# A change to a kernel

A Trainium2 kernel in raw Bass. Each change is traced through the code before it is run; then its result is given, and at the end why.

## The inputs

From the reference program:

~~~python
D_MODEL = 1024
BATCH = 1
SEQ = 256
DEPTH = 2
HEAD_DIM = 64
ATT_WIDTH = D_MODEL // 2
ATT_HEADS = ATT_WIDTH // HEAD_DIM
SG_WIDTH = D_MODEL // 4
SG_GROUPS = 4
SG_GROUP_DIM = SG_WIDTH // SG_GROUPS
CONV_WIDTH = D_MODEL // 4
MIX_WIDTH = ATT_WIDTH + SG_WIDTH + CONV_WIDTH
Q_OFF = 0
K_OFF = Q_OFF + ATT_WIDTH
V_OFF = K_OFF + ATT_WIDTH
SGU_OFF = V_OFF + ATT_WIDTH
SGV_OFF = SGU_OFF + SG_WIDTH
CA_OFF = SGV_OFF + SG_WIDTH
CG_OFF = CA_OFF + CONV_WIDTH
IN_COLS = CG_OFF + CONV_WIDTH
MOBA_BLOCK = 256
MOBA_TOPK = 3
Q_CHUNK = 128
SG_CHUNK = 128
CONV_TAPS = 31
ROPE_THETA = 10000.0
N_EXPERTS = 16
N_EXPERT_GROUPS = 4
EXPERTS_PER_GROUP = N_EXPERTS // N_EXPERT_GROUPS
TOP_K = 2
D_EXPERT = D_MODEL // 2
LN_EPS = 1e-5
NEG = -1e30
DEEPNORM_ALPHA = (2.0 * DEPTH) ** 0.25
DEEPNORM_BETA = (8.0 * DEPTH) ** -0.25
kernel_name = "hymba_moba_gmlp_conformer_grouped_moe"
_drawn_inputs = setup_inputs
def setup_inputs(seed: int = 0) -> dict:
    key = jax.random.key(seed)
    ks = jax.random.split(key, 24)
    f32 = jnp.float32
    nrm = lambda k, shape, sc: jax.random.normal(k, shape, f32) * sc
    gain = lambda k, shape: 1.0 + 0.02 * jax.random.normal(k, shape, f32)
    return {
        "x": jax.random.normal(ks[0], (BATCH, SEQ, D_MODEL), f32),
        "ln_in_g": gain(ks[1], (D_MODEL,)),
        "ln_in_b": nrm(ks[2], (D_MODEL,), 0.02),
        "w_in": nrm(ks[3], (DEPTH, D_MODEL, IN_COLS), D_MODEL ** -0.5),
        "w_out": nrm(ks[4], (DEPTH, MIX_WIDTH, D_MODEL), MIX_WIDTH ** -0.5 * DEEPNORM_BETA),
        "sg_ln_g": gain(ks[5], (DEPTH, SG_WIDTH)),
        "sg_ln_b": nrm(ks[6], (DEPTH, SG_WIDTH), 0.02),
        "sg_w": nrm(ks[7], (DEPTH, SG_GROUPS, SG_CHUNK, SG_CHUNK), SG_CHUNK ** -0.5),
        "sg_b": gain(ks[8], (DEPTH, SG_GROUPS, SG_CHUNK)),
        "conv_w": nrm(ks[9], (DEPTH, CONV_TAPS, CONV_WIDTH), CONV_TAPS ** -0.5),
        "conv_b": nrm(ks[10], (DEPTH, CONV_WIDTH), 0.02),
        "conv_ln_g": gain(ks[11], (DEPTH, CONV_WIDTH)),
        "conv_ln_b": nrm(ks[12], (DEPTH, CONV_WIDTH), 0.02),
        "ln_mix_g": gain(ks[13], (DEPTH, D_MODEL)),
        "ln_mix_b": nrm(ks[14], (DEPTH, D_MODEL), 0.02),
        "w_router": nrm(ks[15], (D_MODEL, N_EXPERTS), D_MODEL ** -0.5),
        "router_bias": nrm(ks[16], (N_EXPERTS,), 0.01),
        "w_gate": nrm(ks[17], (DEPTH, N_EXPERTS, D_MODEL, D_EXPERT), D_MODEL ** -0.5),
        "w_up": nrm(ks[18], (DEPTH, N_EXPERTS, D_MODEL, D_EXPERT), D_MODEL ** -0.5),
        "w_down": nrm(ks[19], (DEPTH, N_EXPERTS, D_EXPERT, D_MODEL), D_EXPERT ** -0.5 * DEEPNORM_BETA),
        "ln_ffn_g": gain(ks[20], (DEPTH, D_MODEL)),
        "ln_ffn_b": nrm(ks[21], (DEPTH, D_MODEL), 0.02),
    }
def setup_inputs(seed=0):
    import zlib
    import numpy as np
    out = dict(_drawn_inputs(seed))
    spreads = {}
    factors = {'sg_ln_g': 14.596,
     'sg_ln_b': 17.202,
     'sg_b': 4.627,
     'conv_b': 3.012,
     'conv_ln_g': 4.413,
     'conv_ln_b': 8.0}
    for name, (base, spread) in spreads.items():
        noise = np.random.default_rng([zlib.crc32(name.encode()), seed]).standard_normal(out[name].shape)
        drawn = base * np.exp(spread * noise) if base else spread * noise
        out[name] = __import__('jax').numpy.asarray(drawn.astype(out[name].dtype))
    for name, factor in factors.items():
        out[name] = (out[name] * factor).astype(out[name].dtype)
    return out
~~~

## The kernel

This version passes the check below. Parts that the changes do not touch are left out, as marked.

~~~python
import math
from contextlib import ExitStack
import numpy as np
import concourse.bass as bass
from concourse import mybir
ALU = mybir.AluOpType
ACT = mybir.ActivationFunctionType
AX_X = mybir.AxisListType.X
AX_XY = mybir.AxisListType.XY
F32 = mybir.dt.float32
BF16 = mybir.dt.bfloat16
I32 = mybir.dt.int32
F32R = mybir.dt.float32r
P = 128
SEQ = 256
TB = SEQ // P
D = 1024
KC = D // P
DEPTH = 2
HD = 64
HEADS = 8
ATT = HEADS * HD
SG = 256
GROUPS = 4
CV = 256
CB = CV // P
TAPS = 31
PAD = TAPS - 1
EXPERTS = 16
EGROUPS = 4
PER_GROUP = EXPERTS // EGROUPS
DE = 512
FC = DE // P
PAIRS = EXPERTS // 2
SLOTS = 64
ROUNDS = SEQ // SLOTS
EPS = 1e-5
NEG = -1e30
ALPHA = (2.0 * DEPTH) ** 0.25
SCALE = HD ** -0.5
BANK = 512
STRIP = 32
UNIT = 4096
RING = 9
MORE_RING = 8
SLABS = 5 + 2
PAIR_UNITS = 6
LAYER_UNITS = SLABS + PAIR_UNITS * PAIRS
SLAB_COLS = [2048, 0, 512, 1536, 1024]
GROUP = 4
TURNS = GROUP * PAIR_UNITS // MORE_RING
ITERS = PAIRS // GROUP
assert GROUP * PAIR_UNITS % MORE_RING == 0
KEEP_START, KEEP_ROUTER, KEEP_SLOTS, KEEP_TURN = 14, 18, 6, 12
GATHER_BANKS = (0, 1, 4, 6)
COMB_BANKS, LAST_COMB_BANKS = (7, 4, 7, 4), (7, 4, 2, 3)
TURNED = 4 * TB
TR_ACT, TR_DVE = TURNED + 3, TURNED + 1
T_WRT = 0
T_COS = T_WRT + KC * STRIP
T_SIN, T_IOTA, T_TIE, T_ID, T_FOLD = T_COS + 64, T_COS + 128, T_COS + 192, T_COS + 208, T_COS + 336
COL_NORMS = 2 * DEPTH
T_COL = T_FOLD + EXPERTS
T_TAPS = T_COL + COL_NORMS * 2 * KC
T_SGB = T_TAPS + CB * (DEPTH * TAPS + DEPTH)
T_BIAS = T_SGB + DEPTH * GROUPS
T_COLS = T_BIAS + EXPERTS
ROUTER_COLS = DEPTH * KC * STRIP
OUT_CHUNKS = [4, 5, 6, 7, 0, 1, 2, 3]
SPLITS = 6
SPLITS_AHEAD = 3
IN_AHEAD = (9, 15)
V_SPLIT = (KC // 2, KC)
IN_CHUNKS = tuple(3 * KC + v for v in V_SPLIT)
IN_DONE = (0, IN_CHUNKS[0], sum(IN_CHUNKS))
LN_TILES = 4 * TB
# ... lines 77 to 90 left out
    cols = t[:, T_COL:T_TAPS].reshape(P, COL_NORMS, 2, KC)
# ... lines 92 to 103 left out
def order_table():
    r = np.arange(P)
    t = np.zeros((P, 3 * P), np.float32)
    t[:, 0:P] = r[:, None] < r[None, :]
    t[:, 2 * P:3 * P] = np.where(r[None, :] > r[:, None], np.float32(NEG), np.float32(0))
    return t
# ... lines 110 to 125 left out
def trunk(nc, x, units, small_cols, order_cols, ln_rows, branch_rows, sgw_cols, out):
    with ExitStack() as ctx:
        def sb(name, shape, dt=F32):
            return ctx.enter_context(nc.sbuf_tensor(name, [P] + shape, dt))
        def sem(name):
            return ctx.enter_context(nc.semaphore(name))
        bank = [ctx.enter_context(nc.psum_tensor(f"bank{i}", [P, BANK], F32)) for i in range(8)]
# ... lines 133 to 186 left out
        slot = sb("slot", [TB, EXPERTS])
# ... lines 188 to 203 left out
        orders = area_b[:, 0:3 * P]
# ... lines 205 to 229 left out
        xe = nc.alloc_sbuf_tensor_at("xe", [P, KC, GROUP * P], F32, offset=xT_at)
        pick = nc.alloc_sbuf_tensor_at("pick", [P, TB, GROUP * P], F32R, offset=area_a_at + 8192)
        back = nc.alloc_sbuf_tensor_at("back", [P, TB, P], F32R, offset=area_b_at + 1024)
        n_hi = nc.alloc_sbuf_tensor_at("n_hi", [P, TB, D], F32R, offset=uv_at)
        n_lo = nc.alloc_sbuf_tensor_at("n_lo", [P, TB, D], F32R, offset=uv_at + 4 * TB * D)
# ... lines 235 to 237 left out
        iota = loaded[:, T_IOTA:T_IOTA + SLOTS]
# ... lines 239 to 313 left out
        class Pass:
            def __init__(self, name, used_sem, landed_sems, unit0, used0, pair0, rounds):
                self.ring = RING if name == "main" else MORE_RING
                self.unit0 = unit0
                self.load0 = unit0
                self.used0 = used0
                self.pair0 = pair0
                self.main = name == "main"
                self.rounds = rounds
                self.used = used_sem
                self.landed = landed_sems
        def moe_sems(name):
            return {k: sem(f"{name}_{k}") for k in (
                "pick", "pick_w", "gathered", "xe", "pick_t", "back", "slot_gate", "silu", "hid", "hid_t", "hidT",
                "gate_done", "y_hi", "y_lo", "comb", "added", "stats")}
        main_sems = moe_sems("moe")
        passes = []
        for l in range(DEPTH):
            m = Pass("main", used, landed, l * LAYER_UNITS + SLABS, l * LAYER_UNITS + SLABS, l * PAIRS, 1)
            m.s = main_sems
            more_used = sem(f"more{l}_used")
            more_landed = [sem(f"more{l}_landed{i}") for i in range(MORE_RING)]
            o = Pass("more", more_used, more_landed, 0, MORE_RING, 0, ROUNDS - 1)
            o.s = moe_sems(f"more{l}")
            o.s["renumber"] = sem(f"more{l}_renumber")
            passes.append((m, o))
        def unit_at(n):
            return ring[:, n % RING, :]
        def wait_unit(pe, n):
            pe.wait_ge(landed[n % RING], 16 * (n // RING + 1))
        def bcast_row(ap1d, n):
            return ap1d.rearrange("(a n) -> a n", a=1).to_broadcast([P, n])
        block = ctx.enter_context(nc.Block())
        @block.sync
        def _(sp):
# ... lines 349 to 351 left out
            def load_slab(l, i, n):
                if n >= RING:
                    sp.wait_ge(used, n - RING + 1)
                src = units[l, i]
                if n == 0:
                    sp.dma_start(unit_at(n)[:, 0:UNIT // 2], src[:, 0:UNIT // 2]).then_inc(first_half_in, 16)
                    sp.dma_start(unit_at(n)[:, UNIT // 2:], src[:, UNIT // 2:]).then_inc(landed[0], 16)
                else:
                    sp.dma_start(unit_at(n), src).then_inc(landed[n % RING], 16)
            def load_pairs(l, ps, pairs, rnd, it):
                for j in range(pairs):
                    for u in range(PAIR_UNITS):
# ... lines 364 to 372 left out
                        else:
                            src = units[l, bass.ds(it * (GROUP * PAIR_UNITS) + (SLABS + k), 1)].rearrange("o p n -> p (o n)")
                        sp.dma_start(ring[:, at, :], src).then_inc(ps.landed[at], 16)
            for l in range(DEPTH):
                main, more = passes[l]
# ... lines 378 to 387 left out
                with sp.If(n > SLOTS):
                    sp.wait_ge(used, (l + 1) * LAYER_UNITS)
                    sp.sem_inc(more.used, MORE_RING)
                    with sp.Fori(0, ROUNDS - 1) as rnd:
                        with sp.Fori(0, ITERS) as it:
                            load_pairs(l, more, GROUP, rnd, it)
                    sp.wait_ge(more.used, MORE_RING + (ROUNDS - 1) * PAIRS * PAIR_UNITS)
            sp.wait_ge(result_ready, 1)
            sp.dma_start(out[0, 0:P, :], h[:, 0, :]).then_inc(out_done, 16)
# ... lines 397 to 402 left out
        def _(pe):
            def keep_clock(at, n):
                for _ in range(n):
                    pe.matmul(bank[at][:, :], ones_bf[:, :], ones_bf[:, :].unsqueeze(1).to_broadcast([P, 4, P]),
                              start=True, stop=True)
            def turn(src, b):
                for half in range(2):
                    dst = bank[2 * b + half]
                    for c in range(4):
                        mm = pe.transpose(dst[:, c * P:(c + 1) * P], src[:, b, (4 * half + c) * P:(4 * half + c + 1) * P], ident)
                    mm.then_inc(tr_pe, 1)
            def sum_strips():
                for n in range(DEPTH):
                    for c in range(KC):
                        q = c % 4 * STRIP
                        mm = pe.matmul(bank[5][q:q + STRIP, 2 * n:2 * n + 2], w_rt[:, c, :], col_par[:, 2 * n + 1, :, c],
                                       start=c < 4, stop=c >= 4)
                mm.then_inc(shift_pe, 1)
            def sum_rows():
                pe.wait_ge(shift_copied, 1)
                for n in range(DEPTH):
                    for i in range(2):
                        at = (2 * n + i) * EXPERTS
                        mm = pe.matmul(bank[7][:, at:at + EXPERTS], strip_sums[:, n, i:i + 1].to_broadcast([P, P]), fold,
                                       start=True, stop=True)
                mm.then_inc(shift_pe, 1)
            def wait_xT(l, b):
                pe.wait_ge(tr_act, TR_ACT * l + TURNED + 2 + b)
                if b == TB - 1:
                    pe.wait_ge(tr_dve, TR_DVE * (l + 1))
# ... lines 433 to 446 left out
            def in_product(l, i, b):
# ... lines 448 to 454 left out
                else:
# ... lines 456 to 462 left out
                    for k, (x, w) in enumerate(((xi_hi[l], w_hi), (xi_lo[l], w_hi), (xi_hi[l], w_lo))):
                        mm = pe.matmul(dst[:, :], x[:, c, b * P:(b + 1) * P], w,
                                       start=c == 0 and k == 0, stop=c == KC - 1 and k == 2)
                        if b == TB - 1 and k == 1:
                            mm.then_inc(in_chunk_used, 1)
                if last:
                    mm.then_inc(used, 1)
                return mm
            def experts(l, ps, pairs, rnd, it):
                s = ps.s
                pairs_before = rnd * PAIRS + it * GROUP
                groups_before = rnd * ITERS + it
                def nth(name, j, k=1, per=1):
                    pe.wait_ge(s[name], pairs_before * per + ((ps.pair0 + j) * per + k))
                def nth_group(name, g, k, per):
                    pe.wait_ge(s[name], groups_before * per + ((ps.pair0 // GROUP + g) * per + k))
                def landed_unit(k):
                    at = (ps.unit0 + k) % ps.ring
                    turns = rnd * (ITERS * TURNS * 16) + it * (TURNS * 16)
                    pe.wait_ge(ps.landed[at], turns + 16 * ((ps.load0 + k) // ps.ring + 1))
                    return ring[:, at, :]
                def first_gather(part):
                    for b in range(TB):
                        nth_group("pick", 0, b + 1, TB)
                        pe.wait_ge(n_hi_ready if part is n_hi else n_lo_ready, TB * l + b + 1)
                        for c in range(4):
                            mm = pe.matmul(bank[GATHER_BANKS[c]][:, :], part[:, b, c * P:(c + 1) * P], pick[:, b, :],
                                           start=b == 0 and part is n_hi, stop=b == TB - 1 and part is n_lo)
                            if b == TB - 1 and part is n_lo:
                                mm.then_inc(s["gathered"], 1)
                def gather(g, chunks):
                    for c in chunks:
                        if c >= 2:
                            nth_group("xe", g, c - 1, KC)
                        elif c == 0 and g:
                            nth("back", GROUP * g - 1)
                            nth("slot_gate", GROUP * g - 1)
                        for b in range(TB):
                            if c == 0:
                                nth_group("pick", g, b + 1, TB)
                            for part in (n_hi, n_lo):
                                mm = pe.matmul(bank[c % 2][:, :], part[:, b, c * P:(c + 1) * P], pick[:, b, :],
                                               start=b == 0 and part is n_hi, stop=b == TB - 1 and part is n_lo)
                        mm.then_inc(s["gathered"], 1)
                def turn_pick(j):
                    nth("pick_w", j)
                    for b in range(TB):
                        mm = pe.transpose(bank[j % 2][:, b * P:(b + 1) * P], pick_w[:, b, :], ident)
                    mm.then_inc(s["pick_t"], 1)
                def gate_up(j):
                    g, at = j // GROUP, (j % GROUP) * P
                    for u in range(4):
                        if ps.main and j == 0:
                            if u in (1, 2):
                                gather(0, (2 * u + 2, 2 * u + 3))
                        elif j % GROUP == 0 and u == 2:
                            gather(g, range(4, KC))
                        w = landed_unit(PAIR_UNITS * j + u).rearrange("p (c m e n) -> p c m e n", c=2, m=2, e=2)
                        for c, m in (((0, 0), (0, 1), (1, 0), (1, 1)) if u < 3 else ((0, 0), (1, 0), (0, 1), (1, 1))):
                            k = 2 * u + c
                            if j % GROUP == 0 and m == 0:
                                nth_group("xe", g, k + 1, KC)
                            for e in range(2):
                                mm = pe.matmul(bank[2 + m][e * SLOTS:(e + 1) * SLOTS, :],
                                               xe[:, k, at + e * SLOTS:at + (e + 1) * SLOTS], w[:, c, m, e, :],
                                               start=k == 0, stop=k == KC - 1)
                            if k == KC - 1 and m == 0:
                                mm.then_inc(s["gate_done"], 1)
                        mm.then_inc(ps.used, 1)
                def turn_hid(j):
                    nth("hid", j)
                    for c in range(FC):
                        mm = pe.transpose(bank[2][:, c * P:(c + 1) * P], hid[:, c * P:(c + 1) * P], ident)
                    mm.then_inc(s["hid_t"], 1)
                def down(j):
                    nth("hidT", j)
                    for n in range(2):
                        w = landed_unit(PAIR_UNITS * j + 4 + n).rearrange("p (k e n) -> p k e n", k=FC, e=2)
                        for k in range(FC):
                            if ps.main and j == pairs - 1 and n == 1 and k == 2:
                                combine(j, (0, 1))
                            for e in range(2):
                                mm = pe.matmul(bank[5 + n][e * SLOTS:(e + 1) * SLOTS, :], hidT[:, k, e * SLOTS:(e + 1) * SLOTS],
                                               w[:, k, e, :], start=k == 0, stop=k == FC - 1)
                        mm.then_inc(ps.used, 1)
                def added(j, k):
                    nth("added", j, k - (2 * l if ps.main else 0), 4)
                def add_rows(j):
                    added(j - 1, 4)
                    for b in range(TB):
                        pe.matmul(bank[LAST_COMB_BANKS[2 + b]][:, :], ident, acc[:, b, BANK:D], start=True, stop=False)
                def combine(j, parts):
                    for k in parts:
                        n, b = k // 2, k % 2
                        if k == 0:
                            nth("back", j)
                        if b == 0:
                            nth("y_lo", j, n + 1, 2)
                        banks = LAST_COMB_BANKS if ps.main and j == pairs - 1 else COMB_BANKS
                        if banks[k] == COMB_BANKS[k] and k >= 2:
                            added(j, k - 1)
                        elif k < 2 and j:
                            added(j - 1, k + 3)
                        rows_in_bank = ps.main and j == pairs - 1 and n == 1
                        for part in (y_hi, y_lo):
                            mm = pe.matmul(bank[banks[k]][:, :], back[:, b, :], part[:, n * BANK:(n + 1) * BANK],
                                           start=part is y_hi and not rows_in_bank, stop=part is y_lo)
                        mm.then_inc(s["comb"], 1)
                fullest_here = None
                if ps.main:
                    first_gather(n_hi)
                    first_gather(n_lo)
                else:
                    gather(0, range(0, 4))
                for j in range(pairs):
                    if ps.main and j == pairs - 1:
                        pe.wait_ge(routed, l + 1)
                        fullest_here = pe.value_load(fullest[0:1, l:l + 1], min_val=0, max_val=SEQ)
                    gate_up(j)
                    if j == 0:
                        turn_pick(0)
                        turn_hid(0)
                    else:
                        combine(j - 1, (0, 1))
                        turn_hid(j)
                        combine(j - 1, (2, 3))
                        turn_pick(j)
                    down(j)
                    if (j + 1) % GROUP == 0 and j + 1 < pairs:
                        gather((j + 1) // GROUP, range(0, 4))
                if ps.main:
                    add_rows(pairs - 1)
                    combine(pairs - 1, (2, 3))
                else:
                    combine(pairs - 1, range(4))
                return fullest_here
            def more_rounds(l):
                with pe.Fori(0, ROUNDS - 1) as rnd:
                    with pe.Fori(0, ITERS) as it:
                        experts(l, passes[l][1], GROUP, rnd, it)
            def layer(l):
# ... lines 604 to 730 left out
                for b in range(TB):
                    pe.wait_ge(strips_copied, TB * l + b + 1)
                    pe.matmul(bank[(5, 4)[b]][:, 64:64 + EXPERTS], part_logits[:, b, :], fold,
                              start=True, stop=True).then_inc(router_pe, 1)
                keep_clock(2, KEEP_ROUTER)
                pe.wait_ge(mask_ready, l + 1)
# ... lines 737 to 765 left out
        def _(act):
            def load_ln_rows(i):
                act.dma_start(ln_par[:, :, :].rearrange("p i n -> p (i n)"), bcast_row(ln_rows[i], 2 * D)).then_inc(par_in, 16)
            def scaled_columns(stage, norm, parts):
                for b, half in parts:
                    act.wait_ge(tr_pe, 4 * stage + 2 * b + half + 1)
                    for i in range(4):
                        c = 4 * half + i
                        act.activation(xT[:, c, b * P:(b + 1) * P], bank[2 * b + half][:, i * P:(i + 1) * P],
                                       ACT.Identity, scale=col_par[:, norm, 0, c:c + 1],
                                       bias=col_par[:, norm, 1, c:c + 1]).then_inc(tr_act, 1)
            def in_x_high(l):
                for b in range(TB):
                    act.wait_ge(tr_dve, TR_DVE * l + 4 * (b + 1))
                    act.wait_ge(tr_act, TR_ACT * l + 4 * (b + 1))
                    act.activation(xi_hi[l][:, :, b * P:(b + 1) * P], xT[:, :, b * P:(b + 1) * P], ACT.Copy)\
                       .then_inc(xi_hi_ready, 1)
# ... lines 783 to 793 left out
            def w_high(l, i):
                n = l * LAYER_UNITS + 5 + i // KC
                if i % KC == 0:
                    act.wait_ge(landed[n % RING], 16 * (n // RING + 1))
                if i >= SPLITS:
                    act.wait_ge(chunk_used, 2 * KC * l + i - SPLITS + 1)
                c = OUT_CHUNKS[i % KC]
                act.activation(w_split[i % SPLITS][:, 0, :], unit_at(n)[:, c * BANK:(c + 1) * BANK], ACT.Copy)\
                   .then_inc(w_hi_ready, 1)
            def half_turned(l, b, half):
                act.wait_ge(tr_pe, 4 * (3 * l + 2) + 2 * b + half + 1)
                act.activation(xT[:, 4 * half:4 * half + 4, b * P:(b + 1) * P],
                               bank[2 * b + half][:, :].rearrange("p (c t) -> p c t", c=4), ACT.Copy).then_inc(tr_act, 1)
            def strips_out(l, b):
                act.wait_ge(strips_pe, TB * l + b + 1)
                act.activation(part_logits[:, b, :], bank[4 + 2 * b][:, 0:P], ACT.Copy).then_inc(strips_copied, 1)
            def x_high(l):
                for half in range(2):
                    for b in range(TB):
                        act.wait_ge(tr_pe, 4 * (3 * l + 1) + TB * half + b + 1)
                        act.activation(x_hi[:, 4 * half:4 * half + 4, b * P:(b + 1) * P],
                                       bank[(5 + 2 * b, b)[half]][:, :].rearrange("p (c t) -> p c t", c=4), ACT.Copy)\
                           .then_inc(x_hi_ready, 1)
            def normal_high(l, b):
                act.wait_ge(norm_ready, 2 * TB * l + TB + b + 1)
                act.activation(n_hi[:, b, :], normal[:, b, :], ACT.Copy).then_inc(n_hi_ready, 1)
            def experts(l, ps, pairs, rnd, it):
                s = ps.s
                pairs_before = rnd * PAIRS + it * GROUP
                groups_before = rnd * ITERS + it
                units_before = pairs_before * PAIR_UNITS
                def nth(name, j, k=1, per=1):
                    act.wait_ge(s[name], pairs_before * per + ((ps.pair0 + j) * per + k))
                def tokens(g):
                    for c in range(KC):
                        act.wait_ge(s["gathered"], groups_before * KC + ((ps.pair0 // GROUP + g) * KC + c + 1))
                        at = GATHER_BANKS[c] if ps.main and g == 0 and c < 4 else c % 2
                        act.activation(xe[:, c, :], bank[at][:, :], ACT.Identity,
                                       scale=col_par[:, 2 * l + 1, 0, c:c + 1], bias=col_par[:, 2 * l + 1, 1, c:c + 1])\
                           .then_inc(s["xe"], 1)
                for j in range(pairs):
                    if j % GROUP == 0:
                        tokens(j // GROUP)
                    nth("gate_done", j)
                    act.activation(silu, bank[2][:, :], ACT.Silu).then_inc(s["silu"], 1)
                    nth("pick_t", j)
                    act.activation(unread, bank[j % 2][:, 0:SEQ], ACT.Copy, accum_out=slot_gate[:, j % 2:j % 2 + 1])\
                       .then_inc(s["slot_gate"], 1)
                    nth("slot_gate", j)
                    if ps.main and j == 0:
                        act.wait_ge(h_ready, 2 * TB * (l + 1))
                    for n in range(2):
                        act.wait_ge(ps.used, units_before + (ps.used0 + PAIR_UNITS * j + 5 + n))
                        act.activation(y_hi[:, n * BANK:(n + 1) * BANK], bank[5 + n][:, :], ACT.Copy,
                                       scale=slot_gate[:, j % 2:j % 2 + 1]).then_inc(s["y_hi"], 1)
            act.preload_act_table(ACT.Identity)
            act.wait_ge(table_in, 16)
            act.wait_ge(shift_pe, 1)
# ... lines 852 to 934 left out
            def inverse_deviations(n):
                for _ in range(n):
                    i = norms[0]
                    norms[0] += 1
                    pool.wait_ge(ln_var, i + 1)
                    pool.tensor_tensor(rstd[:, i:i + 1], var_eps[:, i:i + 1], half_neg[:, :], ALU.pow)\
                        .then_inc(ln_rstd, 1)
# ... lines 942 to 946 left out
            def gain_and_shift(b, first):
                pool.wait_ge(norm_ready, first + b + 1)
                pool.wait_ge(par_in, 16 * (first // TB + 1))
                pool.tensor_tensor(h[:, b, :], normal[:, b, :], ln_par[:, 0, :], ALU.mult).then_inc(gain_step, 1)
                products[0] += 1
                pool.wait_ge(gain_step, products[0])
                pool.tensor_tensor(h[:, b, :], h[:, b, :], ln_par[:, 1, :], ALU.add).then_inc(h_ready, 1)
            def router_weights(n):
                pool.tensor_tensor(w_rt_gain[:, n, :, :], w_rt,
                                   col_par[:, 2 * n + 1, 0, :].unsqueeze(2).to_broadcast([P, KC, STRIP]),
                                   ALU.mult).then_inc(w_rt_scaled, 1)
            def in_w_low(l, i):
                pool.wait_ge(in_hi_ready, IN_DONE[l] + i + 1)
                at, cols = (l * LAYER_UNITS + 1 + i // KC) % RING, slice(i % KC * BANK, (i % KC + 1) * BANK)
                pool.tensor_tensor(in_lo[at][:, cols], ring[:, at, cols], in_hi[i][:, :].bitcast(F32),
                                  ALU.subtract).then_inc(in_lo_ready, 1)
            def rotate(l, i):
                for b in range(TB):
                    pool.wait_ge(rot_products, 2 * TB * l + 2 * i + b + 1)
                    a = by_cos[b].rearrange("p (h x d) -> p h x d", h=HEADS, x=2)
                    s = by_sin[b].rearrange("p (h x d) -> p h x d", h=HEADS, x=2)
                    o = qk_rows[:, b, i * ATT:(i + 1) * ATT].rearrange("p (h x d) -> p h x d", h=HEADS, x=2)
                    pool.tensor_tensor(o[:, :, 0, :], a[:, :, 0, :], s[:, :, 1, :], ALU.subtract)
                    pool.tensor_tensor(o[:, :, 1, :], a[:, :, 1, :], s[:, :, 0, :], ALU.add).then_inc(rot_done, 1)
# ... lines 971 to 999 left out
        def _(dve):
            steps = [0]
            def mark(ins):
                steps[0] += 1
                ins.then_inc(dve_step, 1)
                return steps[0]
            def step(ins):
                dve.wait_ge(dve_step, mark(ins))
            norms = [0]
            def norm_stats(src, b, width):
                parts = max(1, width // BANK)
                w = width // parts
                for k in range(parts):
                    ins = dve.bn_stats(stats[:, b, k, :], src[:, k * w:(k + 1) * w])
                step(ins)
                return norm_variance(b, parts)
            def norm_variance(b, parts):
                i = norms[0]
                norms[0] += 1
                step(dve.bn_aggr(mv[:, b, :], stats[:, b, 0:parts, :]))
                dve.tensor_scalar(var_eps[:, i:i + 1], mv[:, b, 1:2], EPS, None, ALU.add).then_inc(ln_var, 1)
                return i
            def norm_apply(i, src, dst, b, gain, shift, signal):
                step(dve.scalar_tensor_tensor(out=dst, in0=src, scalar=mv[:, b, 0:1], in1=gain,
                                              op0=ALU.subtract, op1=ALU.mult))
                dve.wait_ge(ln_rstd, i + 1)
                dve.scalar_tensor_tensor(out=dst, in0=dst, scalar=rstd[:, i:i + 1], in1=shift,
                                         op0=ALU.mult, op1=ALU.add).then_inc(signal, 1)
            def norm_center(i, src, b):
                dve.wait_ge(ln_rstd, i + 1)
                dve.tensor_scalar(normal[:, b, :], src, mv[:, b, 0:1], rstd[:, i:i + 1], ALU.subtract, ALU.mult)\
                   .then_inc(norm_ready, 1)
            def layer_norms(src, dst, gain, shift, width, signal):
                i = [norm_stats(src(b), b, width) for b in range(TB)]
                for b in range(TB):
                    norm_apply(i[b], src(b), dst(b), b, gain, shift, signal)
            def half_turned(l, b):
                dve.wait_ge(tr_pe, 4 * (3 * l + 2) + 2 * b + 2)
                dve.tensor_copy(xT[:, 4:8, b * P:(b + 1) * P], bank[2 * b + 1][:, :].rearrange("p (c t) -> p c t", c=4))\
                   .then_inc(tr_dve, 1)
            def scaled_columns(stage, norm):
                for b in range(TB):
                    dve.wait_ge(tr_pe, 4 * stage + 2 * b + 2)
                    for c in range(4):
                        dve.tensor_scalar(xT[:, 4 + c, b * P:(b + 1) * P], bank[2 * b + 1][:, c * P:(c + 1) * P],
                                          col_par[:, norm, 0, 4 + c:5 + c], col_par[:, norm, 1, 4 + c:5 + c],
                                          ALU.mult, ALU.add).then_inc(tr_dve, 1)
            def in_x_low(l):
                for b in range(TB):
                    dve.wait_ge(xi_hi_ready, TB * l + b + 1)
                    for half in range(2):
                        x = slice(4 * half, 4 * half + 4), slice(b * P, (b + 1) * P)
                        ins = dve.tensor_tensor(xi_lo[l][:, x[0], x[1]], xT[:, x[0], x[1]],
                                                xi_hi[l][:, x[0], x[1]].bitcast(F32), ALU.subtract)
                    ins.then_inc(xi_lo_ready, 1)
            def w_low(l, i):
                dve.wait_ge(w_hi_ready, 2 * KC * l + i + 1)
                w, c = w_split[i % SPLITS], OUT_CHUNKS[i % KC]
                dve.tensor_tensor(w[:, 1, :], unit_at(l * LAYER_UNITS + 5 + i // KC)[:, c * BANK:(c + 1) * BANK],
                                  w[:, 0, :].bitcast(F32), ALU.subtract).then_inc(w_lo_ready, 1)
# ... lines 1060 to 1068 left out
            def over_sums(l, qb, h0, h1):
                dve.wait_ge(exp_done, 2 * HEADS * l + HEADS * qb + h1)
                step(dve.reciprocal(row_inv[:, qb, h0:h1], row_sum[:, qb, h0:h1]))
                e = (prob0, prob1)[qb][:, h0:h1, :]
                dve.tensor_tensor(e, e, row_inv[:, qb, h0:h1].unsqueeze(2).to_broadcast([P, h1 - h0, (qb + 1) * P]),
                                  ALU.mult).then_inc(prob_ready, 1)
            def residual(l, b, n):
                half = h[:, b, n * BANK:(n + 1) * BANK]
                dve.scalar_tensor_tensor(out=half, in0=half, scalar=ALPHA, in1=bank[4 + 2 * b + n][:, :],
                                         op0=ALU.mult, op1=ALU.add).then_inc(residual_ready, 1)
                dve.wait_ge(residual_ready, 2 * TB * l + TB * n + b + 1)
                return dve.bn_stats(stats[:, b, n, :], half)
            def keep_means():
                step(dve.tensor_copy(in_mean[:, :, :], mv[:, :, 0:1]))
            def layer_input(l, b, norm):
                dve.wait_ge(par_in, 16 * (2 * l + 1))
                step(dve.scalar_tensor_tensor(out=h[:, b, :], in0=h[:, b, :], scalar=in_mean[:, b, :], in1=ln_par[:, 0, :],
                                              op0=ALU.subtract, op1=ALU.mult))
                dve.scalar_tensor_tensor(out=h[:, b, :], in0=h[:, b, :], scalar=rstd[:, norm[b]:norm[b] + 1],
                                         in1=ln_par[:, 1, :], op0=ALU.mult, op1=ALU.add).then_inc(h_ready, 1)
                dve.wait_ge(h_ready, 2 * TB * l + b + 1)
# ... lines 1090 to 1105 left out
                def against(v, n):
                    v = v.rearrange("p (g j) -> p g j", j=4)
                    them = v.unsqueeze(2).to_broadcast([P, n, 4, 4])
                    one = v.unsqueeze(3).to_broadcast([P, n, 4, 4])
                    over, equal = (cmp[:, i, 0:16 * n].rearrange("p (g i j) -> p g i j", i=4, j=4) for i in range(2))
                    dve.tensor_tensor(over, them, one, ALU.is_gt)
                    return dve.tensor_tensor(equal, them, one, ALU.is_equal)
                def earlier(n):
                    equal = cmp[:, 1, 0:16 * n].rearrange("p (g i j) -> p g i j", i=4, j=4)
                    return dve.tensor_tensor(equal, equal, tie.unsqueeze(1).to_broadcast([P, n, 4, 4]), ALU.mult)
                def rank_sum(dst, n):
                    return dve.tensor_reduce(dst, cmp[:, :, 0:16 * n].rearrange("p i (x j) -> p x i j", j=4), AX_XY, ALU.add)
# ... lines 1118 to 1146 left out
            def gates(l):
                ra = rank[:, :, :].rearrange("p b e -> p (b e)")
                dve.tensor_reduce(fullest[:, l:l + 1], bank[5][:, 32:48], AX_X, ALU.max).then_inc(routed, 1)
                step(dve.tensor_tensor(ra, mask_row[:, :, :].rearrange("p b e -> p (b e)"),
                                       score[:, :, :].rearrange("p b e -> p (b e)"), ALU.mult))
                step(dve.tensor_reduce(wsum[:, 0, :], rank[:, :, :], AX_X, ALU.add))
                step(dve.reciprocal(wsum[:, 1, :], wsum[:, 0, :]))
                for b in range(TB):
                    ins = dve.tensor_scalar(gate[:, b, :], rank[:, b, :], wsum[:, 1, b:b + 1], None, ALU.mult)
                step(ins)
                dve.wait_ge(routed, l + 1)
            def router_scores(l, b, i):
                z = rt_e[:, b, :]
                dve.wait_ge(router_pe, TB * l + b + 1)
                step(dve.scalar_tensor_tensor(out=z, in0=router_rows[:, l, 0, :], scalar=mv[:, b, 0:1],
                                              in1=bank[(5, 4)[b]][:, 64:64 + EXPERTS],
                                              op0=ALU.mult, op1=ALU.subtract))
                dve.scalar_tensor_tensor(out=z, in0=z, scalar=rstd[:, i:i + 1], in1=router_rows[:, l, 1, :],
                                         op0=ALU.mult, op1=ALU.subtract).then_inc(score_in, 1)
            def normal_low(l, b):
                dve.wait_ge(n_hi_ready, TB * l + b + 1)
                dve.tensor_tensor(n_lo[:, b, :], normal[:, b, :], n_hi[:, b, :].bitcast(F32), ALU.subtract)\
                   .then_inc(n_lo_ready, 1)
            def experts(l, ps, pairs, rnd, it):
                s = ps.s
                pairs_before = rnd * PAIRS + it * GROUP
                groups_before = rnd * ITERS + it
                units_before = pairs_before * PAIR_UNITS
                def nth(name, j, k=1, per=1):
                    dve.wait_ge(s[name], pairs_before * per + ((ps.pair0 + j) * per + k))
                def picks(g):
                    if ps.rounds > 1:
                        dve.wait_ge(s["renumber"], rnd + 1)
                    for b in range(TB):
                        nums = slot[:, b, bass.ds(it * (2 * GROUP) + 2 * GROUP * g, 2 * GROUP)]
                        dve.tensor_tensor(pick[:, b, :].rearrange("p (e s) -> p e s", s=SLOTS),
                                          iota.unsqueeze(1).to_broadcast([P, 2 * GROUP, SLOTS]),
                                          nums.unsqueeze(2).to_broadcast([P, 2 * GROUP, SLOTS]), ALU.is_equal)\
                           .then_inc(s["pick"], 1)
                def weighted_picks(j):
                    g, at = j // GROUP, (j % GROUP) * P
                    dve.wait_ge(s["pick"], groups_before * TB + ((ps.pair0 // GROUP + g) * TB + TB))
                    wts = gate[:, :, bass.ds(it * (2 * GROUP) + 2 * j, 2)]
                    dve.tensor_tensor(pick_w.rearrange("p b (e s) -> p b e s", e=2),
                                      pick[:, :, at:at + P].bitcast(F32).rearrange("p b (e s) -> p b e s", e=2),
                                      wts.unsqueeze(3).to_broadcast([P, TB, 2, SLOTS]), ALU.mult).then_inc(s["pick_w"], 1)
                def add_back(j, parts):
                    for k in parts:
                        n, b = k // 2, k % 2
                        nth("comb", j, k + 1, 4)
                        a = acc[:, b, n * BANK:(n + 1) * BANK]
                        dve.tensor_tensor(a, a, bank[COMB_BANKS[k]][:, :], ALU.add).then_inc(s["added"], 1)
                def sum_stats(j, parts):
                    for k in parts:
                        n, b = k // 2, k % 2
                        nth("added", j, k + 1 - (2 * l if ps.main else 0), 4)
                        dve.bn_stats(stats[:, b, n, :], acc[:, b, n * BANK:(n + 1) * BANK]).then_inc(s["stats"], 1)
                picks(0)
                if ps.main:
                    normal_low(l, 0)
                    normal_low(l, 1)
                    gates(l)
                weighted_picks(0)
                fullest_here = dve.value_load(fullest[0:1, l:l + 1], min_val=0, max_val=SEQ) if ps.main else None
                for j in range(pairs):
                    nth("silu", j)
                    dve.wait_ge(ps.used, units_before + (ps.used0 + PAIR_UNITS * j + 4))
                    dve.tensor_tensor(hid, silu, bank[3][:, :], ALU.mult).then_inc(s["hid"], 1)
                    if ps.main and j == 1:
                        dve.wait_ge(acc_init, TB * (l + 1))
                    if j:
# ... lines 1218 to 1242 left out
                else:
                    for parts in ((0, 1), (2, 3)):
                        add_back(pairs - 1, parts)
                        sum_stats(pairs - 1, parts)
                    dve.wait_ge(s["stats"], 4 * (rnd * ITERS + it + 1))
                return fullest_here
            x_norm = []
# ... lines 1250 to 1256 left out
            for l in range(DEPTH):
# ... lines 1258 to 1347 left out
                with dve.If(n > SLOTS):
                    dve.wait_ge(rows_kept, TB * (l + 1))
                    with dve.Fori(0, ROUNDS - 1) as rnd:
                        dve.tensor_scalar(slot[:, :, :], slot[:, :, :], -float(SLOTS), None, ALU.add)\
                           .then_inc(more.s["renumber"], 1)
                        with dve.Fori(0, ITERS) as it:
                            experts(l, more, GROUP, rnd, it)
# ... lines 1355 to 1385 left out
def kernel(**inputs):
# ... lines 1387 to 1390 left out
    for name, a in layouts(**{name: np.asarray(a) for name, a in inputs.items()}).items():
        a = np.ascontiguousarray(a)
        arrays[f"in_{name}"] = a
        args.append(nc.dram_tensor(f"in_{name}", a.shape, mybir.dt.from_np(a.dtype), kind="ExternalInput").ap())
    args.append(nc.dram_tensor("out_0", (1, SEQ, D), F32, kind="ExternalOutput").ap())
# ... lines 1396 to 1399 left out
~~~

## The check

Each version is built for the chip and then run in the instruction-level simulator with its race detector on. The run must end, and the outputs must be finite and agree with the reference within bounds. A version can fail by a data race, a semaphore race, a deadlock, NaN or inf, wrong values, a read of memory that it has not written, or a refusal by the build. The simulator fills memory that was never written with NaN and refuses most reads of bytes that still belong to an earlier tile. The race detector takes semaphore waits and drains, with what follows from them, as order. Queue order serves between TensorE's matmuls and transposes, except in the row-tile case below; on another engine it does not order a compute instruction's write after an earlier compute instruction's read, whatever the distance. It also counts as data races, when nothing orders them, two engines on one PSUM bank and 32-partition quadrant, reads included; two matmuls from different row tiles of one tiling mode into one bank and quadrant; and two Pool instructions in which different Q7 cores both read or both write the same 16 partitions, the cores being counted from each operand's start partition. A wait on an engine's compute instruction covers its earlier compute instructions. Most reads of SBUF or PSUM bytes last written under another tensor's name are refused, padding included.

## Change 1, to the kernel above

~~~diff
--- before.py
+++ after.py
@@ -52,7 +52,9 @@
 ITERS = PAIRS // GROUP
 assert GROUP * PAIR_UNITS % MORE_RING == 0
 KEEP_START, KEEP_ROUTER, KEEP_SLOTS, KEEP_TURN = 14, 18, 6, 12
-GATHER_BANKS = (0, 1, 4, 6)
+FIRST_BANKS = (0, 1, 4, 6)
+REST_BANKS = (1, 4, 7, 6)
+GATHERS = {"main": (3 * KC, 3 * TB), "more": (KC, TB)}
 COMB_BANKS, LAST_COMB_BANKS = (7, 4, 7, 4), (7, 4, 2, 3)
 TURNED = 4 * TB
 TR_ACT, TR_DVE = TURNED + 3, TURNED + 1
@@ -322,6 +324,7 @@
                 self.rounds = rounds
                 self.used = used_sem
                 self.landed = landed_sems
+                self.chunks, self.picks = GATHERS[name]
         def moe_sems(name):
             return {k: sem(f"{name}_{k}") for k in (
                 "pick", "pick_w", "gathered", "xe", "pick_t", "back", "slot_gate", "silu", "hid", "hid_t", "hidT",
@@ -474,32 +477,48 @@
                 groups_before = rnd * ITERS + it
                 def nth(name, j, k=1, per=1):
                     pe.wait_ge(s[name], pairs_before * per + ((ps.pair0 + j) * per + k))
-                def nth_group(name, g, k, per):
-                    pe.wait_ge(s[name], groups_before * per + ((ps.pair0 // GROUP + g) * per + k))
+                def before(g, per, parts):
+                    return groups_before * per + (l * per + (g + 1) * parts if ps.main else g * parts)
+                def wait_pick(g, b):
+                    pe.wait_ge(s["pick"], before(g, ps.picks, TB) + (b + 1))
+                def wait_xe(g, k):
+                    pe.wait_ge(s["xe"], before(g, ps.chunks, KC) + k)
                 def landed_unit(k):
                     at = (ps.unit0 + k) % ps.ring
                     turns = rnd * (ITERS * TURNS * 16) + it * (TURNS * 16)
                     pe.wait_ge(ps.landed[at], turns + 16 * ((ps.load0 + k) // ps.ring + 1))
                     return ring[:, at, :]
-                def first_gather(part):
+                def first_pair(part):
                     for b in range(TB):
-                        nth_group("pick", 0, b + 1, TB)
+                        pe.wait_ge(s["pick"], l * ps.picks + (b + 1))
                         pe.wait_ge(n_hi_ready if part is n_hi else n_lo_ready, TB * l + b + 1)
-                        for c in range(4):
-                            mm = pe.matmul(bank[GATHER_BANKS[c]][:, :], part[:, b, c * P:(c + 1) * P], pick[:, b, :],
-                                           start=b == 0 and part is n_hi, stop=b == TB - 1 and part is n_lo)
+                        for c in range(KC):
+                            mm = pe.matmul(bank[FIRST_BANKS[c // 2]][:, c % 2 * P:(c % 2 + 1) * P], part[:, b, c * P:(c + 1) * P],
+                                           pick[:, b, 0:P], start=b == 0 and part is n_hi and c % 2 == 0, stop=b == TB - 1 and part is n_lo,
+                                           skip_group_check=True)
                             if b == TB - 1 and part is n_lo:
                                 mm.then_inc(s["gathered"], 1)
+                def other_pairs(chunks):
+                    for c in chunks:
+                        if c >= 4:
+                            wait_xe(0, c - 3)
+                        for b in range(TB):
+                            if c == 0:
+                                wait_pick(0, b)
+                            for part in (n_hi, n_lo):
+                                mm = pe.matmul(bank[REST_BANKS[c % 4]][:, 0:3 * P], part[:, b, c * P:(c + 1) * P], pick[:, b, P:],
+                                               start=b == 0 and part is n_hi, stop=b == TB - 1 and part is n_lo)
+                        mm.then_inc(s["gathered"], 1)
                 def gather(g, chunks):
                     for c in chunks:
                         if c >= 2:
-                            nth_group("xe", g, c - 1, KC)
+                            wait_xe(g, c - 1)
                         elif c == 0 and g:
                             nth("back", GROUP * g - 1)
                             nth("slot_gate", GROUP * g - 1)
                         for b in range(TB):
                             if c == 0:
-                                nth_group("pick", g, b + 1, TB)
+                                wait_pick(g, b)
                             for part in (n_hi, n_lo):
                                 mm = pe.matmul(bank[c % 2][:, :], part[:, b, c * P:(c + 1) * P], pick[:, b, :],
                                                start=b == 0 and part is n_hi, stop=b == TB - 1 and part is n_lo)
@@ -512,16 +531,17 @@
                 def gate_up(j):
                     g, at = j // GROUP, (j % GROUP) * P
                     for u in range(4):
-                        if ps.main and j == 0:
-                            if u in (1, 2):
-                                gather(0, (2 * u + 2, 2 * u + 3))
-                        elif j % GROUP == 0 and u == 2:
+                        if j % GROUP == 0 and u == 2 and not (ps.main and j == 0):
                             gather(g, range(4, KC))
                         w = landed_unit(PAIR_UNITS * j + u).rearrange("p (c m e n) -> p c m e n", c=2, m=2, e=2)
                         for c, m in (((0, 0), (0, 1), (1, 0), (1, 1)) if u < 3 else ((0, 0), (1, 0), (0, 1), (1, 1))):
                             k = 2 * u + c
-                            if j % GROUP == 0 and m == 0:
-                                nth_group("xe", g, k + 1, KC)
+                            if ps.main and j == 0 and m == 0:
+                                pe.wait_ge(s["xe"], l * ps.chunks + k + 1)
+                            elif ps.main and j == 1 and m == 0:
+                                wait_xe(0, k + 1)
+                            elif j % GROUP == 0 and m == 0:
+                                wait_xe(g, k + 1)
                             for e in range(2):
                                 mm = pe.matmul(bank[2 + m][e * SLOTS:(e + 1) * SLOTS, :],
                                                xe[:, k, at + e * SLOTS:at + (e + 1) * SLOTS], w[:, c, m, e, :],
@@ -536,6 +556,8 @@
                     mm.then_inc(s["hid_t"], 1)
                 def down(j):
                     nth("hidT", j)
+                    if ps.main and j == 0:
+                        wait_xe(0, KC)
                     for n in range(2):
                         w = landed_unit(PAIR_UNITS * j + 4 + n).rearrange("p (k e n) -> p k e n", k=FC, e=2)
                         for k in range(FC):
@@ -570,8 +592,8 @@
                         mm.then_inc(s["comb"], 1)
                 fullest_here = None
                 if ps.main:
-                    first_gather(n_hi)
-                    first_gather(n_lo)
+                    first_pair(n_hi)
+                    first_pair(n_lo)
                 else:
                     gather(0, range(0, 4))
                 for j in range(pairs):
@@ -579,7 +601,12 @@
                         pe.wait_ge(routed, l + 1)
                         fullest_here = pe.value_load(fullest[0:1, l:l + 1], min_val=0, max_val=SEQ)
                     gate_up(j)
-                    if j == 0:
+                    if j == 0 and ps.main:
+                        other_pairs(range(0, 4))
+                        turn_pick(0)
+                        turn_hid(0)
+                        other_pairs(range(4, KC))
+                    elif j == 0:
                         turn_pick(0)
                         turn_hid(0)
                     else:
@@ -824,21 +851,32 @@
                 units_before = pairs_before * PAIR_UNITS
                 def nth(name, j, k=1, per=1):
                     act.wait_ge(s[name], pairs_before * per + ((ps.pair0 + j) * per + k))
-                def tokens(g):
-                    for c in range(KC):
-                        act.wait_ge(s["gathered"], groups_before * KC + ((ps.pair0 // GROUP + g) * KC + c + 1))
-                        at = GATHER_BANKS[c] if ps.main and g == 0 and c < 4 else c % 2
-                        act.activation(xe[:, c, :], bank[at][:, :], ACT.Identity,
+                def tokens(g, chunks, cols):
+                    at = slice(0, P) if cols == P else slice(P, GROUP * P) if cols < GROUP * P else slice(0, GROUP * P)
+                    for c in chunks:
+                        done = (l * ps.chunks + (0 if cols == P else (g + 1) * KC) if ps.main else g * KC)
+                        act.wait_ge(s["gathered"], groups_before * ps.chunks + (done + (c // 2 * 2 + 2 if cols == P else c + 1)))
+                        if cols == P:
+                            src = bank[FIRST_BANKS[c // 2]][:, c % 2 * P:(c % 2 + 1) * P]
+                        elif cols < GROUP * P:
+                            src = bank[REST_BANKS[c % 4]][:, 0:cols]
+                        else:
+                            src = bank[c % 2][:, :]
+                        act.activation(xe[:, c, at], src, ACT.Identity,
                                        scale=col_par[:, 2 * l + 1, 0, c:c + 1], bias=col_par[:, 2 * l + 1, 1, c:c + 1])\
                            .then_inc(s["xe"], 1)
                 for j in range(pairs):
                     if j % GROUP == 0:
-                        tokens(j // GROUP)
+                        tokens(j // GROUP, range(KC), P if ps.main and j == 0 else GROUP * P)
                     nth("gate_done", j)
                     act.activation(silu, bank[2][:, :], ACT.Silu).then_inc(s["silu"], 1)
+                    if ps.main and j == 0:
+                        tokens(0, range(4), 3 * P)
                     nth("pick_t", j)
                     act.activation(unread, bank[j % 2][:, 0:SEQ], ACT.Copy, accum_out=slot_gate[:, j % 2:j % 2 + 1])\
                        .then_inc(s["slot_gate"], 1)
+                    if ps.main and j == 0:
+                        tokens(0, range(4, KC), 3 * P)
                     nth("slot_gate", j)
                     if ps.main and j == 0:
                         act.wait_ge(h_ready, 2 * TB * (l + 1))
@@ -1174,18 +1212,20 @@
                 units_before = pairs_before * PAIR_UNITS
                 def nth(name, j, k=1, per=1):
                     dve.wait_ge(s[name], pairs_before * per + ((ps.pair0 + j) * per + k))
-                def picks(g):
+                def picks(g, e0=0, e1=2 * GROUP):
                     if ps.rounds > 1:
                         dve.wait_ge(s["renumber"], rnd + 1)
+                    n = e1 - e0
                     for b in range(TB):
-                        nums = slot[:, b, bass.ds(it * (2 * GROUP) + 2 * GROUP * g, 2 * GROUP)]
-                        dve.tensor_tensor(pick[:, b, :].rearrange("p (e s) -> p e s", s=SLOTS),
-                                          iota.unsqueeze(1).to_broadcast([P, 2 * GROUP, SLOTS]),
-                                          nums.unsqueeze(2).to_broadcast([P, 2 * GROUP, SLOTS]), ALU.is_equal)\
+                        nums = slot[:, b, bass.ds(it * (2 * GROUP) + 2 * GROUP * g + e0, n)]
+                        dve.tensor_tensor(pick[:, b, e0 * SLOTS:e1 * SLOTS].rearrange("p (e s) -> p e s", s=SLOTS),
+                                          iota.unsqueeze(1).to_broadcast([P, n, SLOTS]),
+                                          nums.unsqueeze(2).to_broadcast([P, n, SLOTS]), ALU.is_equal)\
                            .then_inc(s["pick"], 1)
                 def weighted_picks(j):
                     g, at = j // GROUP, (j % GROUP) * P
-                    dve.wait_ge(s["pick"], groups_before * TB + ((ps.pair0 // GROUP + g) * TB + TB))
+                    made = l * ps.picks + (TB if j == 0 else (g + 2) * TB) if ps.main else (g + 1) * TB
+                    dve.wait_ge(s["pick"], groups_before * ps.picks + made)
                     wts = gate[:, :, bass.ds(it * (2 * GROUP) + 2 * j, 2)]
                     dve.tensor_tensor(pick_w.rearrange("p b (e s) -> p b e s", e=2),
                                       pick[:, :, at:at + P].bitcast(F32).rearrange("p b (e s) -> p b e s", e=2),
@@ -1201,11 +1241,14 @@
                         n, b = k // 2, k % 2
                         nth("added", j, k + 1 - (2 * l if ps.main else 0), 4)
                         dve.bn_stats(stats[:, b, n, :], acc[:, b, n * BANK:(n + 1) * BANK]).then_inc(s["stats"], 1)
-                picks(0)
                 if ps.main:
+                    picks(0, 0, 2)
                     normal_low(l, 0)
                     normal_low(l, 1)
+                    picks(0, 2)
                     gates(l)
+                else:
+                    picks(0)
                 weighted_picks(0)
                 fullest_here = dve.value_load(fullest[0:1, l:l + 1], min_val=0, max_val=SEQ) if ps.main else None
                 for j in range(pairs):
~~~

### Trace

1. Hunks in order.
- Constants: `GATHER_BANKS` is replaced by `FIRST_BANKS = (0, 1, 4, 6)`, `REST_BANKS = (1, 4, 7, 6)` and `GATHERS` (main 24 chunks and 6 picks, more 8 and 2).
- `Pass` gains `chunks` and `picks`.
- PE `experts`: `nth_group` becomes `before`, `wait_pick` and `wait_xe`. `first_gather` becomes `first_pair` (8 chunks of 128 columns, two per bank), and `other_pairs` is new (8 chunks of 384 columns).
- `gate_up`: the inner gathers of pair 0 go, and the xe waits change for j = 0 and 1.
- `down(0)` gains `wait_xe(0, KC)`.
- The pair loop places `other_pairs` around `turn_pick(0)` and `turn_hid(0)`.
- ACT: `tokens` takes chunks and columns and is called three times for main pair 0.
- DVE: `picks` takes an expert range, `weighted_picks` waits on new counts, and the main pass makes its picks in two parts.

2. Do the main totals match the increments? `picks(0, 0, 2)` gives 2, `picks(0, 2)` gives 2 and group 1 gives 2: 6 = 3 * TB per layer. `gathered` gets 8 from `first_pair`, 8 from `other_pairs` and 8 from `gather(1, ...)`: 24. `xe` gets 8 + 8 + 8 from ACT. Layer 1 thus starts at 6, 24 and 24, which is `l * ps.picks` and `l * ps.chunks`. The more pass has one group per iteration, so 8 and 2 scaled by `groups_before` are right. The counts agree.

3. `before` for main, l = 0: g = 0 gives base 8 for xe and 2 for pick; g = 1 gives 16 and 4. In `gate_up`, j = 0 waits for 1..8, j = 1 for 9..16, j = 4 for 17..24. Pairs 2 and 3 read columns 256 and up, written with the same activations that pair 1 waited for. Layer 1, j = 4, waits for 41..48. ACT uses `done` = 0, 8 and 16 for its three kinds, in the order PE produces them.

4. Do two chunks in one bank destroy each other? For b = 0 and n_hi, c = 0 has `start` and writes columns 0:128 of bank 0; c = 1 follows with `start` false into 128:256. The Trainium skill's PSUM page says a starting matmul clears the written-bits of the whole 2 KiB bank in the quadrants it writes, and a later non-starting one overwrites where the bit is clear. So c = 1 overwrites stale data, and the later b and n_lo matmuls accumulate in both halves. No second start reaches the bank within the group. That is the page's idiom of one start and disjoint columns.

5. `skip_group_check=True` is a keyword that no printed line uses elsewhere. It suits an odd chunk that never starts. Nothing printed shows a refusal, so only a small doubt remains.

6. May ACT read a bank while PE still writes it? The first-pair wait is `c // 2 * 2 + 2`: c = 0 and c = 1 both wait for 2, after the last matmul of chunk 1, bank 0's last. Chunks 6 and 7 wait for 8. PE meanwhile finishes other banks only. For the rest, c waits for 8 + c + 1 and PE moves on to another bank.

7. Reuse by `other_pairs(range(0, 4))`: banks 1, 4, 7, 6. `gate_up(0)` has waited for xe 8 by k = 7, so every ACT read of banks 0, 1, 4, 6 is over.

8. Bank 7 is new here. Who may still read it? Before this point it held earlier products, such as the `residual` read by DVE. PE has waited for pick 4, DVE's last increment of `picks(0, 2)`, which covers all earlier DVE work. After that DVE runs `gates`, whose PSUM read is `bank[5][:, 32:48]`. ACT's older reads precede its xe increments, and Pool cannot touch PSUM. That covers bank 7, hidden routing lines included.

9. Second half: c = 4 waits `wait_xe(0, 1)` = 9 for bank 1; c = 7 waits for 12 for bank 6. Each is exactly the read of chunk c - 4 in that bank.

10. After it, `down(0)` writes banks 5 and 6. Bank 6 last held chunk 7, read before xe 16, and `wait_xe(0, KC)` is 16. Bank 5 was read by `gates`, earlier on DVE than hid(0), for which `turn_hid(0)` waited. `combine(0, (0, 1))` into banks 7 and 4 and `turn_pick(1)` into bank 1 come after `down(0)`, so that same wait covers them.

11. `turn_pick(0)` writes bank 0, whose readers of chunks 0 and 1 ended by xe 8. `other_pairs` does not use bank 0, so ACT's `slot_gate` read and the hidden DVE use of the turned picks meet no new writer. Bank 2 is likewise untouched.

12. Can the new order deadlock?
- ACT goes: eight first tokens, gate_done, silu, four tokens, pick_t, slot_gate, four tokens, y_hi.
- PE goes: first_pair, gate_up, four gathers, turn_pick, turn_hid, four gathers, down.
- The four tokens need only the four gathers; pick_t needs pick_w, which DVE makes after `gates`; `turn_hid` needs silu and `used`, both already given.
- The last four gathers need xe 9..12, given before ACT blocks on pick_t. `down(0)` needs xe 16, given before ACT waits on `used`.

No cycle appears. DVE's j = 0 lines after hid are partly left out, but the hid_t, pick_t and slot_gate that they can need here all precede `down`.

13. `pick` bytes: `picks(0, 2)` writes columns 128:512 while PE reads 0:128, which are disjoint. `weighted_picks(0)` reads 0:128 after count 2; j = 1..3 wait for 4; j = 4 and up wait for 6. The conditional parses as the whole main sum or `(g + 1) * TB`; in the more pass that is 2 per iteration.

14. Group 1's picks are called in left-out lines. They overwrite `pick`, which `other_pairs` reads. DVE's wait at j = 1 for `used` up to unit 10 follows PE's second-half gathers in queue order, so any call after that point is ordered.

15. `xe` writes: the first tokens touch columns 0:128, the rest 128:512. PE reads of 0:128 in `gate_up(0)` do not overlap the later writes. Group 1's tokens rewrite all 512 columns only after `gathered` 17, issued after `down(3)` and thus after all of group 0's reads. Each column is written under `xe` before its read.

16. Removed waits: the old `gather(0, ...)` waits inside `gate_up` guarded banks 0 and 1, which that place no longer writes. The more pass keeps `gather` with `wait_xe(g, c - 1)`, base `groups_before * 8`, as before.

17. Operands: `bass.ds(e0, n)` with n = 2 or 6 stays within 16 experts (0:2, 2:8); the destination widths 128 and 384 equal n * 64. Matmul widths 128 and 384 fit a bank. No SBUF tensor is added.

18. Forecast: no fault was found. The riskiest new accesses are the shared-bank groups of `first_pair`, closed by the single start at `c % 2 == 0` together with the paired wait `c // 2 * 2 + 2`, and the reuse of banks 4, 6 and 7, closed by `wait_xe(0, KC)` in `down(0)`. The residual risk lies in left-out lines and the builder's keyword. The version is expected to pass.

Verdict before the run: it passes the check (chance of passing: 87 in 100).

### Result

The version passed the check. It also gave the right result on a Trainium2 chip.

## Why change 1 passed

A near version failed with a data race:

~~~text
PsumBankConflict: PSUM bank conflict (core 0): Activation READ(bank0) and the earlier PE WRITE(bank0) both use PSUM bank 0, partitions 0-31, and nothing orders them: the earlier instruction is PE instruction #547 and engine Activation is only synchronized with PE instructions through #544.
Prior Instruction I-1616 :  PE Matmult out=[dt.float32@bank0_set+384:[[512, 128], [1, 128]]] in=[dt.float32r@pick_99_set+512:[[1024, 128], [1, 128]], dt.float32r@n_lo_102_set+1408:[[2048, 128], [1, 128]]] start_tensor_calc=False stop_tensor_calc=True tile_size=(128, 128) tile_position=(0, 0)  update:S[moe_gathered]++1
[cut]
~~~

From that version to this one:

~~~diff
--- before.py
+++ after.py
@@ -53,5 +53,5 @@
 assert GROUP * PAIR_UNITS % MORE_RING == 0
 KEEP_START, KEEP_ROUTER, KEEP_SLOTS, KEEP_TURN = 14, 18, 6, 12
-FIRST_BANKS = (0, 1)
+FIRST_BANKS = (0, 1, 4, 6)
 REST_BANKS = (1, 4, 7, 6)
 GATHERS = {"main": (3 * KC, 3 * TB), "more": (KC, TB)}
@@ -494,6 +494,6 @@
                         pe.wait_ge(n_hi_ready if part is n_hi else n_lo_ready, TB * l + b + 1)
                         for c in range(KC):
-                            mm = pe.matmul(bank[FIRST_BANKS[c // 4]][:, c % 4 * P:(c % 4 + 1) * P], part[:, b, c * P:(c + 1) * P],
-                                           pick[:, b, 0:P], start=b == 0 and part is n_hi, stop=b == TB - 1 and part is n_lo,
+                            mm = pe.matmul(bank[FIRST_BANKS[c // 2]][:, c % 2 * P:(c % 2 + 1) * P], part[:, b, c * P:(c + 1) * P],
+                                           pick[:, b, 0:P], start=b == 0 and part is n_hi and c % 2 == 0, stop=b == TB - 1 and part is n_lo,
                                            skip_group_check=True)
                             if b == TB - 1 and part is n_lo:
@@ -856,7 +856,7 @@
                     for c in chunks:
                         done = (l * ps.chunks + (0 if cols == P else (g + 1) * KC) if ps.main else g * KC)
-                        act.wait_ge(s["gathered"], groups_before * ps.chunks + (done + c + 1))
+                        act.wait_ge(s["gathered"], groups_before * ps.chunks + (done + (c // 2 * 2 + 2 if cols == P else c + 1)))
                         if cols == P:
-                            src = bank[FIRST_BANKS[c // 4]][:, c % 4 * P:(c % 4 + 1) * P]
+                            src = bank[FIRST_BANKS[c // 2]][:, c % 2 * P:(c % 2 + 1) * P]
                         elif cols < GROUP * P:
                             src = bank[REST_BANKS[c % 4]][:, 0:cols]
~~~

The likeliest break is the early read of a bank that holds two chunks. Each chunk increments `gathered`, yet a PSUM conflict is counted by bank and quadrant, whatever the columns. The line that keeps it right waits for `c // 2 * 2 + 2`: chunk 0 waits for 2, when chunk 1, the last writer of bank 0, is done.

The near version put four chunks in bank 0 and waited for `done + c + 1`. Its message names PE #547: output `bank0_set+384` and input `n_lo_102_set+1408`, which is 1024 + 384, so b = 1, chunk 3. Activation was synchronized through #544, three matmuls earlier, which is chunk 0's last. The read is likely chunk 0's, after `gathered` 1. The deciding rule stands in the message and in the Trainium skill's PSUM page, which says such a pair raises an error on the chip when the two accesses coincide; no chip run of the near version is shown.

The same diff changes `start`. In the near version each chunk starts in a shared bank and clears its neighbours' written-bits, so the b = 1 n_hi matmul would overwrite b = 0's partial sum in chunks 0 to 2 and 4 to 6. That follows from the PSUM page; the message does not report it. `c % 2 == 0` leaves one start per bank.

The trace in hindsight. The forecast was right. Step 6 decided it, quoting `c // 2 * 2 + 2` and closing the very conflict in the near version's message; step 4 closed the written-bits with one start per bank. Recounted: 2 + 2 + 2 = 6 picks, 3 * 8 = 24 chunks, xe waits 9 and 12 for rest chunks 4 and 7, xe 16 before `down(0)`, `used` at `used0` + 10 for j = 1, which is step 14's unit 10 counted within the pass. Step 8 on older readers of bank 7, step 12 on DVE's j = 0 lines and step 14 on where group 1's picks are called rest partly on left-out lines. The pass settles step 5's doubt: the builder accepts `skip_group_check=True` here.

To carry over. When a change packs several accumulation groups into one PSUM bank and quadrant, check that each reader on another engine waits for the last writer there, not only of its own columns, or that the later writer waits for the reader. Check too that, where such groups are open at once, no matmul after the first issued there starts.
